# A change to a kernel

A Trainium2 kernel in Tile. Each change is traced through the code before it is run; then its result is given, and at the end why.

## The inputs

From the reference program:

~~~python
D_MODEL = 1024
BATCH = 1
SEQ = 256
DEPTH = 1
MEM_TOKENS = 256
EPS = 1e-6
MLA_HEADS = 8
MLA_NOPE = 64
MLA_ROPE = 32
MLA_V = 64
MLA_Q_RANK = 256
MLA_KV_RANK = 128
ROPE_BASE = 10000.0
Q_BLOCK = 128
HY_WIDTH = D_MODEL - MLA_HEADS * MLA_V
HY_ORDER = 2
HY_DIRS = 2
HY_BANDS = 16
HY_EMB = 1 + 2 * HY_BANDS
HY_FFN = 64
HY_TARGET = 1e-2
HY_FAST_PCT = 0.3
HY_SLOW_PCT = 1.5
OFF_Q = 0
OFF_KV = OFF_Q + MLA_Q_RANK
OFF_KR = OFF_KV + MLA_KV_RANK
OFF_HY = OFF_KR + MLA_ROPE
IN_COLS = OFF_HY + 3 * HY_WIDTH
MEM_HEADS = 4
MEM_HEAD_DIM = D_MODEL // MEM_HEADS
N_GROUPS = 4
EXPERTS_PER_GROUP = 8
TOP_K_IN_GROUP = 2
D_EXPERT = 256
D_MIX = D_MODEL
D_LRU = D_MIX // 2
D_ATTN = D_MIX - D_LRU
N_LRU_BLOCKS = 8
LRU_BLOCK = D_LRU // N_LRU_BLOCKS
CONV_WIDTH = 4
LRU_C = 8.0
N_HEADS = 8
HEAD_DIM = D_ATTN // N_HEADS
MOBA_BLOCK = 256
MOBA_TOPK = 3
Q_CHUNK = 32
REL_BUCKETS = 32
REL_MAX_DIST = 128
N_EXPERTS = N_GROUPS * EXPERTS_PER_GROUP
EXPERT_TOPK = 2
MOE_ROWS = 128
N_MOD = 6
def setup_inputs(seed=0):
    out = dict(first_inputs(seed))
    for name, value in second_inputs(seed + 1).items():
        if name != "x":
            out[name + "_2"] = value
    return out
def setup_inputs(seed=0):
    import zlib
    import numpy as np
    out = dict(_drawn_inputs(seed))
    spreads = {}
    factors = {'q_norm_g': 2.975,
     'hy_freq': 5.737,
     'attn_out_g': 3.166,
     'hy_out_g': 2.954,
     'cross_norm_g': 8.0,
     'mem_norm_g': 5.685,
     'ffn_norm_g': 3.702,
     'b_route_group': 7.656,
     'b_route_expert': 4.25,
     'final_norm_g': 20.798,
     'b_ada_2': 3.617,
     'conv_b_2': 8.0,
     'w_gate_a_2': 3.259,
     'b_gate_a_2': 64.0,
     'b_gate_x_2': 23.312,
     'rel_bias_2': 2.814,
     'norm_lru_g_2': 94.589,
     'norm_attn_g_2': 79.118,
     'ln1_b_2': 2.69,
     'b_router_group_2': 38.42,
     'b_router_expert_2': 60.756,
     'ln2_b_2': 2.76}
    for name, (base, spread) in spreads.items():
        noise = np.random.default_rng([zlib.crc32(name.encode()), seed]).standard_normal(out[name].shape)
        drawn = base * np.exp(spread * noise) if base else spread * noise
        out[name] = __import__('jax').numpy.asarray(drawn.astype(out[name].dtype))
    for name, factor in factors.items():
        out[name] = (out[name] * factor).astype(out[name].dtype)
    return out
~~~

## The kernel

This version passes the check below. Parts that the changes do not touch are left out, as marked.

~~~python
import math
from contextlib import ExitStack
import numpy as np
import concourse.bass as bass
import concourse.tile as tile
from concourse import mybir
F32 = mybir.dt.float32
F32R = mybir.dt.float32r
BF16 = mybir.dt.bfloat16
I32 = mybir.dt.int32
AF = mybir.ActivationFunctionType
ALU = mybir.AluOpType
AX = mybir.AxisListType
PSUM = bass.MemoryType.PSUM
P = 128
S = 256
D = 1024
TT = S // P
KD = D // P
EPS = 1e-6
MODS = (0, 1, 2, 3, 4, 5)
GATES = (2, 5)
LN_EPS = 1e-5
HY = 512
NE = 32
ALPHA = 2.0 ** 0.25
PC = {}
def _pc_layout():
    off = 0
    def add(name, n):
        nonlocal off
        PC[name] = (off, n)
        off += n
    add("mixg", 8)
    add("memg", 8)
    add("crossg", 8)
    add("ffng", 8)
    add("ffngp", 8)
    add("qg", 2)
    add("kvg", 1)
    add("convw0", 12)
    add("convw1", 12)
    add("convw2", 12)
    add("convb", 12)
    add("skip", 8)
    add("attng", 4)
    add("hyg", 4)
    add("hb1", 1)
    add("hf0", 1)
    add("hb2", 1)
    add("hf1", 1)
    add("negt", 2)
    add("c", 8)
    add("cw2", 16)
    add("cb2", 4)
    add("ba2", 4)
    add("bx2", 4)
    add("lam2", 4)
    add("nlru2", 4)
    add("nattn2", 4)
    for j in (0, 1, 3, 4):
        add(f"mod{j}", 8)
    for j in (3, 4):
        add(f"mod{j}p", 8)
    return off
NPC = _pc_layout()
CS = {"ident": (0, 128), "ones": (128, 128), "tri": (256, 128), "iota": (384, 128), "iota8": (512, 8), "onec": (520, 8),
      "iota1": (528, 128), "trii": (656, 32), "anti": (688, 128)}
NCS = 816
def _col(v):
    return np.ascontiguousarray(np.asarray(v).reshape(-1, P).T)
def _consts():
# ... lines 73 to 94 left out
    t = np.arange(S, dtype=np.float64)
    th = 2 * np.pi * np.mod(np.outer(t, 2 * np.arange(P) + 1), 1024) / 1024
    ff = np.concatenate([np.cos(th), -np.sin(th)], 1)
    ffp = np.ascontiguousarray(ff.reshape(P, 2, 2, P)).astype(f32)
# ... lines 99 to 116 left out
def _chunks_cols(w, width):
    k, c = w.shape[0] // P, w.shape[1]
    return np.ascontiguousarray(w.reshape(k, P, c // width, width).transpose(2, 1, 0, 3)).reshape(c // width, P, k * width)
def _chunks_rows(w, ks):
    k, c = w.shape[0] // P, w.shape[1]
    return np.ascontiguousarray(w.reshape(k // ks, ks, P, c).transpose(0, 2, 1, 3)).reshape(k // ks, P, ks * c)
def prep(inp):
# ... lines 124 to 131 left out
    def put(name, cols):
        o, n = PC[name]
        assert cols.shape[1] == n, name
        pc[: cols.shape[0], o : o + n] = cols
# ... lines 136 to 154 left out
    for j in (0, 1, 3, 4):
        put(f"mod{j}", _col(g["b_ada_2"][0].reshape(6, D)[j]))
    for j in (3, 4):
        put(f"mod{j}p", g["b_ada_2"][0].reshape(6, D)[j].reshape(P, 8))
    put("cw2", _col(g["conv_w_2"][0]))
    put("cb2", _col(g["conv_b_2"][0]))
# ... lines 161 to 190 left out
    def router(wg, we):
        r = np.concatenate([wg, we], 1)
        return np.ascontiguousarray(r.reshape(KD, P, 36).transpose(1, 0, 2))
# ... lines 194 to 204 left out
    a["wada"] = g["w_ada_2"][0].reshape(4, 2, P, 6, D).transpose(3, 0, 2, 1, 4).reshape(6, 4, P, 2048)
    a["bada"] = g["b_ada_2"].reshape(6, 4, 256)
    w2 = g["w_in_2"][0]
    a["win2"] = _chunks_cols(w2[:, :2048], 256)
    a["wv2"] = _chunks_rows(w2[:, 2048:], 4)
    def blockdiag(m):
        o = np.zeros((P, 4, P), np.float32)
        for n in range(8):
            r = (n % 2) * 64
            o[r : r + 64, n // 2, r : r + 64] = m[n]
        return o
# ... lines 216 to 222 left out
class Kern:
    def __init__(self, tc, d, ctx):
        self.tc, self.nc, self.d = tc, tc.nc, d
        self.cst = ctx.enter_context(tc.tile_pool(name="cst", bufs=1))
        self.sm = ctx.enter_context(tc.tile_pool(name="sm", bufs=2))
        self.psp = ctx.enter_context(tc.tile_pool(name="psp", bufs=1, space=PSUM))
        self.rings, self.turn, self.nsplit = [], 0, 0
    def open_ring(self, ctx, name, bufs, side="left"):
        pool = ctx.enter_context(self.tc.tile_pool(name=name, bufs=bufs, side=side, reuse_waits="tile"))
        ring = {"pool": pool, "used": [-1] * bufs, "next": 0, "name": name}
        self.rings.append(ring)
        ctx.callback(self.rings.remove, ring)
    def ps(self, name="ps"):
        return self.psp.tile([P, 512], F32, tag="ps", name=name, bufs=5)
    def pq(self, name):
        return self.psp.tile([P, 512], F32, tag="pq", name=name, bufs=3)
    def big(self, i, name, dt=F32):
        return self.cst.tile([P, 2048], dt, tag=f"b{i}", name=name)
    def tokens(self, b):
        return b.rearrange("p (t d) -> p t d", t=TT)
    def w(self, src, name="w", among=None, but=()):
        ring = min((r for r in self.rings if r["name"] in (among or r["name"]) and r["name"] not in but), key=lambda r: r["used"][r["next"]])
        ring["used"][ring["next"]] = self.turn
        ring["next"] = (ring["next"] + 1) % len(ring["used"])
        self.turn += 1
        t = ring["pool"].tile([P, 2048], F32, tag="w", name=name)
        n = src.shape[1]
        self.nc.sync.dma_start(t[:, :n], src)
        return t
    def c(self, name):
        o, n = CS[name]
        return self.cs[:, o : o + n]
    def p(self, name, i=0, n=1):
        o, _ = PC[name]
        return self.pc[:, o + i : o + i + n]
    def mm(self, out, lhsT, rhs, start, stop):
        return self.nc.tensor.matmul(out, lhsT, rhs, start=start, stop=stop)
    def mm3(self, out, lhsT, rhs, start, stop):
        (lh, ll), (rh, rl) = lhsT, rhs
        self.mm(out, lh, rh, start, False)
        self.mm(out, lh, rl, False, False)
        self.mm(out, ll, rh, False, stop)
    def tr(self, out, in_):
        n = in_.shape[0]
        return self.nc.tensor.transpose(out, in_, self.c("ident")[:n, :n])
    def rsqrt(self, src, mul, add, n, name):
        V = self.nc.vector
        v = self.sm.tile([P, n], F32, tag=f"rv{n}", name=name + "v")
        V.tensor_scalar(v, src, float(mul), float(add), ALU.mult, ALU.add)
        ih = self.sm.tile([P, n], I32, tag=f"ri{n}", name=name + "i")
        V.tensor_scalar(ih, v.bitcast(I32), 1, None, ALU.logical_shift_right)
        yi = self.sm.tile([P, n], I32, tag=f"ry{n}", name=name + "y", bufs=6)
        V.tensor_scalar(yi, ih, -1.0, 1597463007.0, ALU.mult, ALU.add)
        y = yi.bitcast(F32)
        a = self.sm.tile([P, n], F32, tag=f"ra{n}", name=name + "a")
        for _ in range(3):
            V.tensor_tensor(a, y, y, ALU.mult)
            V.scalar_tensor_tensor(a, a, -0.5, v, ALU.mult, ALU.mult)
            V.scalar_tensor_tensor(y, a, 1.5, y, ALU.add, ALU.mult)
        return y
    def bcast(self, ps_out, col):
        for t in range(TT):
            dg = self.sm.tile([P, P], F32, tag="diag", name="dg", bufs=2)
            self.nc.vector.tensor_scalar(dg, self.c("ident"), col[:, t : t + 1], None, ALU.mult)
            self.mm(ps_out[:, t * P : (t + 1) * P], self.c("ones"), dg, True, True)
    def sumsq(self, src, name):
        o = self.sm.tile([P, TT], F32, tag="ssq", name=name, bufs=4)
        for t in range(TT):
            j = self.sm.tile([P, D], BF16, tag="junk", name="junk", bufs=1)
            self.nc.scalar.activation(j, src[:, t, :], AF.Square, accum_out=o[:, t : t + 1])
        return o
    def colsum(self, out, sq):
        for t in range(TT):
            self.mm(out[:, t : t + 1], sq[:, t * P : (t + 1) * P], self.c("onec")[:, 0:1], True, True)
    def split(self, wt, half, pool):
        src = wt[:, half * 1024 : (half + 1) * 1024]
        hi, lo = (pool.tile([P, 1024], F32R, tag="w" + n, name="w" + n, bufs=3) for n in ("hi", "lo"))
        self.nc.scalar.copy(hi, src)
        self.nsplit += 1
        eng = self.nc.gpsimd if self.nsplit % 3 == 0 else self.nc.vector
        eng.tensor_tensor(lo, src, hi.bitcast(F32), ALU.subtract)
        return hi, lo
    def split_act(self, ps, hi, lo, scale, bias=None):
        A, V = self.nc.scalar, self.nc.vector
        if bias is None:
            A.activation(hi, ps, AF.Copy, scale=scale)
            V.scalar_tensor_tensor(lo, ps, scale, hi.bitcast(F32), ALU.mult, ALU.subtract)
        else:
            t = self.sm.tile([P, S], F32, tag="spl", name="spl", bufs=2)
            A.activation(t, ps, AF.Identity, scale=scale, bias=bias)
            V.tensor_copy(hi, t)
            V.tensor_tensor(lo, t, hi.bitcast(F32), ALU.subtract)
    def gemm_t(self, wt, src, pool):
        ph = self.ps()
        for half in range(2):
            hi, lo = (z.rearrange("p (k c) -> p k c", k=4) for z in self.split(wt, half, pool))
            for kk in range(4):
                k = 4 * half + kk
                for j in range(2):
                    cols = slice(j * P, (j + 1) * P)
                    self.mm3(ph[:, j * S : (j + 1) * S], (hi[:, kk, cols], lo[:, kk, cols]), (src[0][:, k, :], src[1][:, k, :]), k == 0 and j == 0, k == KD - 1 and j == 1)
        return ph
    def gemm_tok(self, srcT, wsrc, ks, pool, k0=0):
        pm = [[self.ps(f"pm{t}{n}") for n in range(2)] for t in range(TT)]
        for c, sw in enumerate(wsrc):
            wt = self.w(sw)
            for kk in range(2):
                hi, lo = self.split(wt, kk, pool)
                k = 2 * c + kk
                for t in range(TT):
                    toks = slice(t * P, (t + 1) * P)
                    for n in range(2):
                        cols = slice(n * 512, (n + 1) * 512)
                        self.mm3(pm[t][n], (srcT[0][:, k0 + k, toks], srcT[1][:, k0 + k, toks]), (hi[:, cols], lo[:, cols]), k == 0, k == ks - 1)
        return pm
    def softmax_rows(self, ps, out, scale=None):
        nc = self.nc
        pv = ps.rearrange("p (t k) -> p t k", t=TT)
        nm = self.sm.tile([P, TT], F32, tag="nm", name="nm", bufs=4)
# ... lines 342 to 344 left out
        sm = self.sm.tile([P, TT], F32, tag="smx", name="smx", bufs=4)
# ... lines 346 to 351 left out
    def probs_t(self, p, pt):
        ps = self.pq("pst")
        for kt in range(TT):
            for qt in range(TT):
                self.tr(ps[:, kt * S + qt * P : kt * S + (qt + 1) * P], p[:, qt, kt * P : (kt + 1) * P])
        self.nc.scalar.copy(pt.rearrange("p a b -> p (a b)"), ps)
    def halves(self, b):
        return b.rearrange("p (k t) -> p k t", k=KD)
    def phase_a(self, c1, c2, after_first_part):
        nc, d, tc = self.nc, self.d, self.tc
        V, A, G = nc.vector, nc.scalar, nc.gpsimd
        pl = c1.enter_context(tc.tile_pool(name="pa1", bufs=1))
        pr = c2.enter_context(tc.tile_pool(name="pa", bufs=1, side="right"))
        def L(shape, name, dt=F32, tag=None, bufs=1):
            return pl.tile(shape, dt, tag=tag or name, name=name, bufs=bufs)
        def R(shape, name, dt=F32, tag=None, bufs=1):
            return pr.tile(shape, dt, tag=tag or name, name=name, bufs=bufs)
        def big(i, name, dt=F32):
            return pr.tile([P, 2048], dt, tag=f"q{i}", name=name)
        zc = L([33, 384], "zc", tag="vv")
        zt, hw1, hw2 = zc[:, 0:256], zc[:, 256:320], L([64, 64], "hw2")
        xt = big(4, "xt")
        nc.sync.dma_start(xt, d["xt"].rearrange("p k t -> p (k t)"))
        for t, n in ((zt, "zt"), (hw1, "hw1"), (hw2, "hw2")):
            nc.scalar.dma_start(t, d[n])
        xt = self.halves(xt)
        xl, xh = (self.halves(self.big(i, n, F32R)) for i, n in ((1, "xl"), (2, "xh")))
        win = [self.w(d["win"][0])]
        nc.sync.dma_start(self.cs, d["cs"])
        win += [self.w(d["win"][1]), self.w(d["win"][2])]
        dec, hw3 = big(0, "dec"), big(2, "hw3")[:65, :]
        nc.sync.dma_start(hw3, d["hw3"])
        nc.sync.dma_start(dec, d["decay"].to_broadcast([P, 2048]))
        ff, gg = L([P, 2, 2, P], "ff"), L([P, 2, 2, P], "gg")
        rope = L([P, 3 * S], "rope")
        nc.sync.dma_start(ff, d["ff"])
        win.append(self.w(d["win"][3]))
        nc.sync.dma_start(rope, d["rope"])
        self.scratch = lambda name: L([P, 512], name, tag="od")
        self.ada, self.ada_tiles, self.ada_next = self.conditioning(), [], 0
        filler = self.filler
# ... lines 393 to 441 left out
        self.colsum(ps[:, 0:TT], sxk)
        rx = self.rsqrt(ps[:, 0:TT], 1.0 / D, EPS, TT, "rx")
        phs.append(self.gemm_t(win[1], xs, pr))
        rxb = L([P, S], "rxb")
# ... lines 446 to 450 left out
        hyena_in(1, 10, phs[1])
        nc.sync.dma_start(gg, d["gg"])
        nc.sync.dma_start(self.x, d["x"].rearrange("(t p) d -> p t d", p=P))
        self.router_weights()
        self.bias_rows(pl)
# ... lines 456 to 506 left out
        rx2 = self.sm.tile([P, TT], F32, name="rx2")
        V.tensor_tensor(rx2, rx, rx, ALU.mult)
        vq = self.sm.tile([P, 4], F32, name="vq")
        V.scalar_tensor_tensor(vq[:, 0:2], pcol[:, 0:2], 0.5, rx2, ALU.mult, ALU.mult)
        V.tensor_tensor(vq[:, 2:4], pcol[:, 2:4], rx2, ALU.mult)
        rqk = self.rsqrt(vq, 1.0 / P, EPS, 4, "rqk")
        rq = self.sm.tile([P, TT], F32, name="rq")
        V.scalar_tensor_tensor(rq, rqk[:, 0:2], 96.0 ** -0.5, rx, ALU.mult, ALU.mult)
        rkv = self.sm.tile([P, TT], F32, name="rkv")
# ... lines 516 to 518 left out
        def squares(src_ps, key, first):
            q = L([P, S], "sqt", bufs=2)
            if first:
                accs[key] = L([P, S], "sqa" + key, tag="tkr" if key == "h" else "rxb")
                A.activation(accs[key], src_ps, AF.Square)
            else:
                A.activation(q, src_ps, AF.Square)
                G.tensor_tensor(accs[key], accs[key], q, ALU.add)
# ... lines 527 to 604 left out
        mraw, sqm = mm_[:, 0], mm_[:, 1]
        nc.sync.dma_start(mraw, d["memt"].rearrange("p k t -> p (k t)"))
        memt = self.halves(mraw)
        def scores(h):
            ph = self.pq("psc")
            for t in range(TT):
                self.mm(ph[:, t * S : (t + 1) * S], qt[:, h, t * P : (t + 1) * P], kt[:, h, :], True, True)
            e = R([P, TT, S], "e", bufs=3)
            self.softmax_rows(ph, e)
            return e
        def flip(e):
            pt = R([P, TT * S], "pt", bufs=3).rearrange("p (a b) -> p a b", a=TT)
            self.probs_t(e, pt)
            return pt
        def values(h, pts):
            po = self.pq("po")
            for k in range(TT):
                for j in range(2):
                    self.mm(po[64 * j : 64 * j + 64, :S], vv[:, k, (h + j) * 64 : (h + j + 1) * 64], pts[j][:, k, :], k == 0, k == 1)
            squares(po[:, :S], "a", h == 0)
            self.split_act(po[:, :S], mixh[:, h // 2, :], mixl[:, h // 2, :], self.p("attng", h // 2))
        def memory():
            A.activation(sqm, mraw, AF.Square)
            V.tensor_reduce(sms, sqm.rearrange("p (k t) -> p t k", k=KD), AX.X, ALU.add)
            for k in range(KD):
                g = self.p("memg", k)
                A.activation(mh[:, k, :], memt[:, k, :], AF.Copy, scale=g)
                V.scalar_tensor_tensor(ml[:, k, :], memt[:, k, :], g, mh[:, k, :].bitcast(F32), ALU.mult, ALU.subtract)
# ... lines 633 to 645 left out
        self.colsum(pcol[:, 0:2], sms)
        rm = self.rsqrt(pcol[:, 0:2], 1.0 / D, EPS, TT, "rm")
        pb = self.ps()
        self.bcast(pb, rm)
# ... lines 650 to 653 left out
        self.colsum(pcol[:, 2:4], accs["a"])
        rha = self.rsqrt(pcol[:, 0:4], 1.0 / HY, EPS, 4, "rha")
        def project(half, r):
            pm = self.gemm_tok((mixh, mixl), [d["wout"][2 * half + c] for c in range(2)], 4, pr, 4 * half)
            for t in range(TT):
                for n in range(2):
                    xs_ = self.x[:, t, n * 512 : (n + 1) * 512]
                    V.scalar_tensor_tensor(xs_, pm[t][n], r[:, t : t + 1], xs_, ALU.mult, ALU.add)
        mk = self.halves(big(2, "mk"))
        def mem_keys(c):
            ph = self.gemm_t(self.w(d["wmk"][c]), (mh, ml), pr)
            V.tensor_tensor(mk[:, 2 * c : 2 * c + 2, :], ph.rearrange("p (j t) -> p j t", j=2),
                            rmb.rearrange("p (j t) -> p j t", j=1).broadcast_to([P, 2, S]), ALU.mult)
# ... lines 667 to 673 left out
        mem_keys(3)
        rc = self.rsqrt(self.sumsq(self.x, "sx1"), 1.0 / D, EPS, TT, "rc")
        rc16 = self.sm.tile([P, TT], F32, name="rc16")
        V.tensor_scalar(rc16, rc, 1.0 / 16.0, None, ALU.mult)
        self.transposed(self.x, lambda k: (xh[:, k, :], xl[:, k, :]), lambda k: (self.p("crossg", k), None))
        mv = big(0, "mv").rearrange("p (t d) -> p t d", t=TT)
        pm = self.gemm_tok((mh, ml), [d["wmv"][c] for c in range(4)], KD, pr)
        for t in range(TT):
            for n in range(2):
                A.activation(mv[:, t, n * 512 : (n + 1) * 512], pm[t][n], AF.Copy, scale=rm[:, t : t + 1])
        mq = self.halves(big(1, "mq"))
        oh_ = self.halves(big(3, "oh", F32R))
        ol_ = self.halves(big(4, "ol", F32R))
        def queries(c):
            ph = self.gemm_t(self.w(d["wmq"][c]), (xh, xl), pr)
            A.copy(mq[:, 2 * c : 2 * c + 2, :].rearrange("p j t -> p (j t)"), ph)
        def cross_scores(h):
            ph = self.pq("psc")
            for t in range(TT):
                for k in range(2):
                    self.mm(ph[:, t * S : (t + 1) * S], mq[:, 2 * h + k, t * P : (t + 1) * P], mk[:, 2 * h + k, :], k == 0, k == 1)
            e = R([P, TT, S], "e", bufs=3)
            self.softmax_rows(ph, e, rc16)
            return e
        def cross_values(h, pt):
            po = self.pq("po")
            for j in range(2):
                for k in range(TT):
                    self.mm(po[:, j * S : (j + 1) * S], mv[:, k, h * 256 + j * P : h * 256 + (j + 1) * P], pt[:, k, :], k == 0, k == 1)
            hi, lo = (z[:, 2 * h : 2 * h + 2, :].rearrange("p j t -> p (j t)") for z in (oh_, ol_))
            A.copy(hi, po)
            V.tensor_tensor(lo, po, hi.bitcast(F32), ALU.subtract)
        queries(0)
        queries(1)
        e = cross_scores(0)
        pm = None
        for h in range(4):
            if h + 2 < 4:
                queries(h + 2)
            pt = flip(e)
            if h < 3:
                e = cross_scores(h + 1)
            cross_values(h, pt)
        pm = self.gemm_tok((oh_, ol_), [d["wmo"][c] for c in range(4)], KD, pr)
        for t in range(TT):
            for n in range(2):
                xs_ = self.x[:, t, n * 512 : (n + 1) * 512]
                V.tensor_tensor(xs_, pm[t][n], xs_, ALU.add)
    def transposed(self, src, dst, affine, plain=None):
        A = self.nc.scalar
        for kk in range(4):
            ph = self.ps()
            for j in range(2):
                for t in range(TT):
                    k = 2 * kk + j
                    self.tr(ph[:, j * S + t * P : j * S + (t + 1) * P], src[:, t, k * P : (k + 1) * P])
            for j in range(2):
                k = 2 * kk + j
                g, b = affine(k)
                pj = ph[:, j * S : (j + 1) * S]
                if plain is None:
                    hi, lo = dst(k)
                    self.split_act(pj, hi, lo, g, b)
                elif b is None:
                    A.activation(plain(k), pj, AF.Copy, scale=g)
                else:
                    A.activation(plain(k), pj, AF.Identity, scale=g, bias=b)
    def conditioning(self):
        nc, d = self.nc, self.d
        G = nc.gpsimd
        sc = self.cst.tile([P, KD], F32, name="sc")
        nc.scalar.activation(sc, self.p("c", 0, 8), AF.Silu)
        self.modd = self.tc.dram_tile([6, D], F32, name="modd")
        cz = self.cst.tile([P, KD, 32], F32, name="cz")
        G.memset(cz, 0.0)
        G.tensor_copy(cz[:, :, 0], sc)
        yield
        for j in MODS:
            pm = self.ps("pada")
            if j in GATES:
                bada = self.scratch("bada")
                nc.gpsimd.dma_start(bada[:4, :256], d["bada"][j])
            for k in range(KD):
                if k % 2 == 0:
                    wt = self.ada_tiles.pop(0)
                for q in range(4):
                    rows = slice(32 * q, 32 * q + 32)
                    if j in GATES and k == 0:
                        self.mm(pm[rows, :256], self.c("ident")[:4, q : q + 32], bada[:4, :256], True, False)
                    c0 = (k % 2) * D + q * 256
                    self.mm(pm[rows, :256], cz[:, k, :], wt[:, c0 : c0 + 256], j not in GATES and k == 0, k == KD - 1)
                if k in (1, 3, 5):
                    yield
            part = self.scratch("part")
            nc.scalar.copy(part[:, :256], pm[:, :256])
            nc.gpsimd.dma_start(self.modd[j : j + 1].rearrange("o (q n) -> (o q) n", q=4), part.rearrange("(q r) n -> q r n", r=32)[:, 0, :256])
            yield
    def ada_load(self, n):
        for _ in range(n):
            j, c = divmod(self.ada_next, 4)
            self.ada_next += 1
            self.ada_tiles.append(self.w(self.d["wada"][MODS[j], c]))
    def ada_run(self, n):
        for _ in range(n):
            next(self.ada)
    def filler(self, n):
        for _ in range(n):
            self.ada_load(1)
            self.ada_run(1)
    def mod(self, j):
        return self.modd[j : j + 1, :]
    def mod_cols(self, t, j, natural):
        src = self.mod(j)
        if natural:
            self.nc.sync.dma_start(t, src.rearrange("o (p k) -> (o p) k", k=KD))
        else:
            with self.nc.allow_non_contiguous_dma(reason="a thousand words"):
                self.nc.sync.dma_start(t, src.rearrange("o (k p) -> (o p) k", p=P))
        self.nc.vector.tensor_tensor(t, t, self.p(f"mod{j}p" if natural else f"mod{j}", 0, KD), ALU.add)
    def bias_rows(self, pool):
        nc, d = self.nc, self.d
        rel = pool.tile([33, 8], F32, name="rel")
        ohb = pool.tile([33, 384], F32, tag="od", name="ohb")
        nc.gpsimd.memset(rel[32:33, :], -1.0e30)
        nc.scalar.dma_start(rel[0:32, :], d["relb"])
        nc.scalar.dma_start(ohb, d["oh"])
        ph = self.ps()
        self.mm(ph[:8, :384], rel, ohb, True, True)
        bd = pool.tile([8, 384], F32, tag="sq", name="bd")
        nc.vector.tensor_copy(bd, ph[:8, :384])
        self.bdd = self.tc.dram_tile([8, 384], F32, name="bdd")
        nc.scalar.dma_start(self.bdd, bd)
    def before_b(self, pool):
        nc, d = self.nc, self.d
        V, A = nc.vector, nc.scalar
        def T(shape, name):
            return pool.tile(shape, F32, name=name)
        self.bda, self.bdx = T([P, 4, P], "bda"), T([P, 4, P], "bdx")
        nc.sync.dma_start(self.bda, d["bda"])
        nc.sync.dma_start(self.bdx, d["bdx"])
        self.fg = T([P, D], "fg")
        nc.sync.dma_start(self.fg, d["fg"].to_broadcast([P, D]))
        self.sh1, self.sc1 = T([P, KD], "sh1"), T([P, KD], "sc1")
        self.mod_cols(self.sh1, 0, False)
        self.mod_cols(self.sc1, 1, False)
        V.tensor_scalar(self.sc1, self.sc1, 1.0, None, ALU.add)
        base = self.bdd[0:8, 0:384]
        flip = self.big(1, "flip").rearrange("p (b h k) -> p b h k", b=2, h=8)
        for b, off in ((0, 0), (1, P)):
            nc.gpsimd.dma_start(flip[:, b], bass.AP(base.tensor, base.offset + off, [[1, P], [384, 8], [1, P]]))
        yield
        self.bt = T([P, 8, 2, P], "bt")
# ... lines 826 to 839 left out
        V.tensor_scalar(pl, s2, 1.0 / 19, 1.0 / 17, ALU.mult, ALU.add)
        for j in range(15, 0, -2):
            V.tensor_tensor(pl, pl, s2, ALU.mult)
            V.tensor_scalar(pl, pl, 1.0 / j, None, ALU.add)
        V.tensor_tensor(pl, pl, s_, ALU.mult)
        V.tensor_scalar(ab, ab, 0.0, None, ALU.max)
        V.scalar_tensor_tensor(pl, pl, 2.0, ab, ALU.mult, ALU.add)
        self.sn8 = T([P, 4], "sn8")
        V.tensor_scalar(self.sn8, pl, -8.0, None, ALU.mult)
    def stats(self, src, name):
        V = self.nc.vector
        mv = self.sm.tile([P, TT, 2], F32, tag="mv", name=name, bufs=2)
        for t in range(TT):
            st = self.sm.tile([P, 2, 6], F32, tag="bst", name="bst", bufs=2)
            for i in range(2):
                V.bn_stats(st[:, i, :], src[:, t, i * 512 : (i + 1) * 512])
            V.bn_aggr(mv[:, t, :], st)
        return mv
    def norm_affine(self, x, g, b):
        V = self.nc.vector
        mv = self.stats(x, "mva")
        for t in range(TT):
            V.scalar_tensor_tensor(x[:, t, :], x[:, t, :], mv[:, t, 0:1], g, ALU.subtract, ALU.mult)
        r = self.rsqrt(mv[:, :, 1], 1.0, LN_EPS, TT, "ln")
        for t in range(TT):
            V.scalar_tensor_tensor(x[:, t, :], x[:, t, :], r[:, t : t + 1], b, ALU.mult, ALU.add)
    def phase_b(self, poolx, pool):
        nc, d = self.nc, self.d
        V, A, G = nc.vector, nc.scalar, nc.gpsimd
        x, n = self.x, self.tokens(self.big(2, "nb"))
        bt, sn8 = self.bt, self.sn8
        def T(shape, name, dt=F32, tag=None, bufs=1):
            return pool.tile(shape, dt, tag=tag or name, name=name, bufs=bufs)
        def X(shape, name, dt=F32, tag=None, bufs=1):
            return poolx.tile(shape, dt, tag=tag or name, name=name, bufs=bufs)
        self.scratch = lambda name: T([P, 512], name, tag="thy", bufs=2)
        self.ada_load(4)
        sb = self.sm.tile([P, TT, 2], F32, name="sb")
        st = self.sm.tile([P, TT, 2, 6], F32, name="stb")
        for i in range(2):
            for t in range(TT):
                cols = slice(i * 512, (i + 1) * 512)
                (G if t else V).tensor_tensor(n[:, t, cols], x[:, t, cols], self.fg[:, cols], ALU.mult)
                j = self.sm.tile([P, 512], BF16, tag="junk", name="junk", bufs=1)
                A.activation(j, x[:, t, cols], AF.Square, accum_out=sb[:, t, i : i + 1])
                V.bn_stats(st[:, t, i, :], n[:, t, cols])
        ss = self.sm.tile([P, TT], F32, name="ss")
        V.tensor_tensor(ss, sb[:, :, 0], sb[:, :, 1], ALU.add)
        r = self.rsqrt(ss, 1.0 / D, EPS, TT, "rb")
        mv = self.sm.tile([P, TT, 2], F32, tag="mv", name="mvb", bufs=2)
        for t in range(TT):
            V.bn_aggr(mv[:, t, :], st[:, t])
        va = self.sm.tile([P, TT], F32, name="va")
        V.tensor_tensor(va, mv[:, :, 1], r, ALU.mult)
        V.tensor_tensor(va, va, r, ALU.mult)
        f = self.rsqrt(va, 1.0, LN_EPS, TT, "rb2")
        V.tensor_tensor(f, f, r, ALU.mult)
        ra = self.sm.tile([P, TT], F32, name="ra")
        V.tensor_scalar(ra, r, ALPHA, None, ALU.mult)
        for t in range(TT):
            A.activation(x[:, t, :], n[:, t, :], AF.Copy, scale=ra[:, t : t + 1])
            V.tensor_scalar(n[:, t, :], n[:, t, :], mv[:, t, 0:1], f[:, t : t + 1], ALU.subtract, ALU.mult)
        uh, ul = self.halves(self.big(1, "uh", F32R)), T([P, KD, S], "ul", F32R)
        self.ada_run(4)
        self.transposed(n, lambda k: (uh[:, k, :], ul[:, k, :]), lambda k: (self.sc1[:, k : k + 1], self.sh1[:, k : k + 1]))
        def gemm_t(c):
            return self.gemm_t(self.w(d["win2"][c]), (uh, ul), pool)
        xc = T([P, 4, S], "xc")
        for c in range(2):
            ph = gemm_t(c)
            up = T([P, 2, 259], "bup", bufs=2)
            G.memset(up[:, :, 0:3], 0.0)
            A.copy(up[:, :, 3:259], ph.rearrange("p (j t) -> p j t", j=2))
            for j in range(2):
                i = 2 * c + j
                A.activation(xc[:, i, :], up[:, j, 3:259], AF.Identity, scale=self.p("cw2", 12 + i), bias=self.p("cb2", i))
                for q in range(3):
                    V.scalar_tensor_tensor(xc[:, i, :], up[:, j, q : q + 256], self.p("cw2", 4 * q + i), xc[:, i, :], ALU.mult, ALU.add)
        rg, ig = T([P, 4, S], "rg"), T([P, 4, S], "ig")
        for i in range(4):
            ph = self.ps()
            self.mm(ph[:, :S], self.bda[:, i, :], xc[:, i, :], True, True)
            self.mm(ph[:, S:], self.bdx[:, i, :], xc[:, i, :], True, True)
            A.activation(rg[:, i, :], ph[:, :S], AF.Sigmoid, bias=self.p("ba2", i))
            A.activation(ig[:, i, :], ph[:, S:], AF.Sigmoid, bias=self.p("bx2", i))
        av, th = T([P, 4, S], "av"), T([P, 4, S], "th")
        V.tensor_tensor(rg, rg, sn8.rearrange("p (i o) -> p i o", o=1).broadcast_to([P, 4, S]), ALU.mult)
        A.activation(th, rg, AF.Tanh, scale=-1.0)
        A.activation(av, rg, AF.Exp)
        G.tensor_tensor(rg, av, av, ALU.mult)
        V.scalar_tensor_tensor(th, rg, 1.0, th, ALU.add, ALU.mult)
        V.tensor_scalar(th, th, 2.0e-34, None, ALU.max)
        A.activation(th, th, AF.Sqrt)
        G.tensor_tensor(ig, ig, xc, ALU.mult)
        V.tensor_tensor(ig, ig, th, ALU.mult)
        hs = T([P, 4, S], "hs", tag="xc")
        for i in range(4):
            V.tensor_tensor_scan(hs[:, i, :], av[:, i, :], ig[:, i, :], 0.0, ALU.mult, ALU.add)
        qk = X([P, 2, 4, S], "qk")
        for m in range(2):
            for c in range(2):
                ph = gemm_t(4 + 2 * m + c)
                V.tensor_copy(qk[:, m, 2 * c : 2 * c + 2, :].rearrange("p j t -> p (j t)"), ph)
# ... lines 943 to 958 left out
        def squares(src, key, first_):
            if first_:
                accs[key] = X([P, S], "bsq" + key)
                A.activation(accs[key], src, AF.Square)
            else:
                q = X([P, S], "bsqt", bufs=2)
                A.activation(q, src, AF.Square)
                G.tensor_tensor(accs[key], accs[key], q, ALU.add)
        def scores(h):
            i, j = divmod(h, 2)
            rows = slice(64 * j, 64 * j + 64)
            qh, kh = qk[rows, 0, i, :], qk[rows, 1, i, :]
            ph = self.pq("psc")
            self.mm(ph[:, 0 : 2 * P], qh[:, P:], kh, True, True)
            self.mm(ph[:, 2 * P : 3 * P], qh[:, 0:P], kh[:, 0:P], True, True)
            e = T([P, 3 * P], "be", bufs=2)
            V.scalar_tensor_tensor(e[:, : 2 * P], ph[:, : 2 * P], 0.125, bt[:, h].rearrange("p b k -> p (b k)"), ALU.mult, ALU.add)
            V.scalar_tensor_tensor(e[:, 2 * P :], ph[:, 2 * P : 3 * P], 0.125, bt[:, h, 1, :], ALU.mult, ALU.add)
            nm = self.sm.tile([P, TT], F32, tag="nm", name="nm", bufs=4)
            sm = self.sm.tile([P, TT], F32, tag="smx", name="smx", bufs=4)
            parts = ((0, slice(2 * P, 3 * P)), (1, slice(0, 2 * P)))
            for t, cols in parts:
                V.tensor_reduce(nm[:, t : t + 1], e[:, cols], AX.X, ALU.max, negate=True)
                A.activation(e[:, cols], e[:, cols], AF.Exp, bias=nm[:, t : t + 1], accum_out=sm[:, t : t + 1])
            V.reciprocal(sm, sm)
            for t, cols in parts:
                V.tensor_scalar(e[:, cols], e[:, cols], sm[:, t : t + 1], None, ALU.mult)
            return e
        def flip(e):
            pst = self.pq("bpt")
            for b, s_ in enumerate((2, 0, 1)):
                self.tr(pst[:, b * P : (b + 1) * P], e[:, s_ * P : (s_ + 1) * P])
            pt = T([P, 3 * P], "bpts", bufs=3)
            A.copy(pt, pst[:, : 3 * P])
            return pt
        def values(i, pts):
            po = self.pq("bpo")
            for j in range(2):
                h = 2 * i + j
                o = po[64 * j : 64 * j + 64, :]
                self.mm(o[:, 0:S], vv[:, 0, h * 64 : h * 64 + 64], pts[j][:, 0 : 2 * P], True, False)
                self.mm(o[:, P:S], vv[:, 1, h * 64 : h * 64 + 64], pts[j][:, 2 * P : 3 * P], False, True)
            squares(po[:, :S], "a", i == 0)
            self.split_act(po[:, :S], mgh[:, 4 + i, :], mgl[:, 4 + i, :], self.p("nattn2", i))
        def project(half, r):
            pm = self.gemm_tok((mgh, mgl), [d["wout2"][2 * half + c] for c in range(2)], 4, pool, 4 * half)
            for t in range(TT):
                for q in range(2):
                    cols = slice(q * 512, (q + 1) * 512)
                    y = T([P, 512], "thy", bufs=2)
                    V.scalar_tensor_tensor(y, pm[t][q], r[:, t : t + 1], g1[:, cols], ALU.mult, ALU.mult)
                    G.tensor_tensor(x[:, t, cols], x[:, t, cols], y, ALU.add)
        for c in range(2):
            ph = gemm_t(2 + c)
            A.activation(gy[:, 2 * c : 2 * c + 2, :].rearrange("p j t -> p (j t)"), ph, AF.Gelu_apprx_tanh)
        g1 = T([P, D], "g1")
        nc.sync.dma_start(g1, self.mod(2).to_broadcast([P, D]))
        e, pts = scores(0), []
        for h in range(8):
            nxt = scores(h + 1) if h < 7 else None
            self.filler(1)
            pts.append(flip(e))
            e = nxt
            if h % 2:
                values(h // 2, pts[h - 1 :])
            if h == 2:
                V.tensor_tensor(hs, hs, gy, ALU.mult)
                for i in range(4):
                    squares(hs[:, i, :], "l", i == 0)
                    self.split_act(hs[:, i, :], mgh[:, i, :], mgl[:, i, :], self.p("nlru2", i))
                pcol = self.ps("bcol")
                self.colsum(pcol[:, 0:2], accs["l"])
                rl = self.rsqrt(pcol[:, 0:2], 1.0 / 512, LN_EPS, 2, "rl")
        project(0, rl)
        self.router2()
        pcol = self.ps("bcol")
        self.colsum(pcol[:, 0:2], accs["a"])
        ra = self.rsqrt(pcol[:, 0:2], 1.0 / 512, LN_EPS, 2, "rr")
        project(1, ra)
        self.filler(4)
        ln1g, ln1b = T([P, D], "ln1g", tag="ig"), T([P, D], "ln1b", tag="av")
        nc.sync.dma_start(ln1g, d["ln1g"].to_broadcast([P, D]))
        nc.sync.dma_start(ln1b, d["ln1b"].to_broadcast([P, D]))
        self.norm_affine(x, ln1g, ln1b)
        mv = self.stats(x, "mvn")
        r = self.rsqrt(mv[:, :, 1], 1.0, LN_EPS, TT, "ln2")
        self.n = self.tokens(self.big(2, "nm"))
        for t in range(TT):
            V.tensor_scalar(self.n[:, t, :], x[:, t, :], mv[:, t, 0:1], r[:, t : t + 1], ALU.subtract, ALU.mult)
    def last(self, out):
        nc, x = self.nc, self.x
        V = nc.vector
        for i in range(2):
            for t in range(TT):
                cols = slice(i * 512, (i + 1) * 512)
                (nc.gpsimd if t else V).tensor_tensor(self.acc[:, t, cols], self.acc[:, t, cols], self.g2[:, cols], ALU.mult)
                V.scalar_tensor_tensor(x[:, t, cols], x[:, t, cols], ALPHA, self.acc[:, t, cols], ALU.mult, ALU.add)
        self.norm_affine(x, self.ln2g, self.ln2b)
        o = out.rearrange("(t p) d -> p t d", p=P)
        for t in range(TT):
            nc.sync.dma_start(o[:, t], x[:, t])
    def moe(self, n, r, acc, wr, br, weights, gp, bp, spare, apart, during):
        nc, d = self.nc, self.d
        V, A, G = nc.vector, nc.scalar, nc.gpsimd
        fresh = acc is None
        with ExitStack() as ctx:
            pool = ctx.enter_context(self.tc.tile_pool(name="moe", bufs=1, side="right", reuse_waits="tile"))
            def T(shape, name, dt=F32, tag=None, bufs=1):
                return pool.tile(shape, dt, tag=tag or name, name=name, bufs=bufs)
            def bc(ap, shape):
                return ap.broadcast_to(shape)
            def load(pair):
                return [[self.w(d[m][2 * pair + e], but=apart if pair == NE // 2 - 1 else ()) for e in range(2)] for m in weights]
            ahead = [load(0), load(1)]
            work = during()
            nt = self.halves(self.big(1, "nt"))
            for kk in range(4):
                ph = self.ps()
                for j in range(2):
                    for t in range(TT):
# ... lines 1079 to 1094 left out
            def s4(name, *shape):
                return T([P, TT, *shape], name)
            def first(diff, io, name):
                sh = [P, TT, diff.shape[2]]
                cand = s4(name + "c", sh[2])
                V.scalar_tensor_tensor(cand, diff, 0.0, bc(io.rearrange("p (o e) -> p o e", o=1), sh), ALU.is_equal, ALU.mult)
                mn = s4(name + "m", 1)
                V.tensor_reduce(mn, cand, AX.X, ALU.min)
                oh = s4(name + "o", sh[2])
                V.tensor_tensor(oh, cand, bc(mn, sh), ALU.is_equal)
                return oh
# ... lines 1106 to 1134 left out
            def spread(src, name):
                o = T([P, TT, NE], name)
                for t in range(TT):
                    V.tensor_tensor(o[:, t].rearrange("p (g e) -> p g e", g=4),
                                    bc(go[:, t, :].rearrange("p (g o) -> p g o", o=1), [P, 4, 8]),
                                    bc(src[:, t, :].rearrange("p (o e) -> p o e", o=1), [P, 4, 8]), ALU.mult)
                return o
# ... lines 1142 to 1144 left out
            self.mm(pr[:, 0:32], tri, me[:, 0], True, True)
            self.mm(pr[:, 32:64], ones, me[:, 0], True, False)
            self.mm(pr[:, 32:64], tri, me[:, 1], False, True)
            for t in range(TT):
                self.mm(pr[:32, 64:65], me[:, t], self.c("onec")[:, 0:1], t == 0, t == 1)
# ... lines 1150 to 1174 left out
            def gather(oh, xe, width):
                per = 512 // width
                for kk in range(0, KD, per):
# ... lines 1178 to 1185 left out
                    for k in range(kk, kk + per):
                        g, pk = gp[:, k : k + 1], pg_[:, (k - kk) * width : (k - kk + 1) * width]
                        if k % 2 and bp is None:
                            A.activation(xe[:, k, :], pk, AF.Copy, scale=g)
                        elif k % 2:
# ... lines 1191 to 1193 left out
                        else:
                            V.tensor_scalar(xe[:, k, :], pk, g, bp[:, k : k + 1], ALU.mult, ALU.add)
            def back(ohw, rows, tag=""):
                pst = self.pq("pst")
                for t in range(TT):
                    self.tr(pst[:rows, t * P : (t + 1) * P], ohw[:, t, :])
                s = T([P, S], "s" + tag, F32R, bufs=1 if tag else 2)
                V.tensor_scalar(s[:rows], pst[:rows, :S], 0.0, None, ALU.is_gt)
                ws = T([P, 1], "ws", bufs=3)
                V.tensor_reduce(ws[:rows], pst[:rows, :S], AX.X, ALU.add)
                return s, ws
            def hidden(xe, gu, ws, rows, tag=""):
                pgu = self.ps("pgu")
                for part, ws_ in enumerate(gu):
# ... lines 1208 to 1211 left out
                sl = T([P, 256], "sl")
                A.activation(sl[:rows], pgu[:rows, 0:256], AF.Silu)
                hw = T([P, 2, P], "hw" + tag, bufs=1 if tag else 2)
                V.scalar_tensor_tensor(hw[:rows], pgu[:rows, 256:512].rearrange("p (q j) -> p j q", j=2), ws[:rows],
                                       sl[:rows].rearrange("p (q j) -> p j q", j=2), ALU.mult, ALU.mult)
                return hw
            first_add = [fresh, fresh]
            def scatter(hw, down, s, rows):
                pt = self.pq("pht")
                for j in range(2):
                    self.tr(pt[:, j * P : j * P + rows], hw[:rows, j, :])
                ht = T([P, 2, P], "ht", bufs=2)
                A.copy(ht[:, :, :rows], pt[:, :256].rearrange("p (j s) -> p j s", j=2)[:, :, :rows])
                pys = []
                for half in range(2):
                    py = self.ps("py")
# ... lines 1228 to 1232 left out
                for half, py in enumerate(pys):
                    cols = slice(half * 512, half * 512 + 512)
                    yh = T([P, 512], "yh", F32R, bufs=3)
                    yl = T([P, 512], "yl", F32R, bufs=2)
                    A.copy(yh[:rows], py[:rows])
                    V.tensor_tensor(yl[:rows], py[:rows], yh[:rows].bitcast(F32), ALU.subtract)
                    for t in range(TT):
                        pa = self.pq("pacc")
                        self.mm(pa, s[:rows, t * P : (t + 1) * P], yh[:rows], True, False)
                        self.mm(pa, s[:rows, t * P : (t + 1) * P], yl[:rows], False, True)
                        if first_add[half]:
                            V.tensor_copy(acc[:, t, cols], pa)
                        else:
                            V.tensor_tensor(acc[:, t, cols], pa, acc[:, t, cols], ALU.add)
                    first_add[half] = False
            i4 = bc(iota1[:, 0:64].rearrange("p (o s) -> p o s", o=1), [P, 4, 64])
            def prepare(quad):
                oh = T([P, TT, S], "oh", F32R, bufs=2)
                ohw = T([P, TT, S], "ohw", bufs=2)
                for t in range(TT):
                    e4 = rank[:, t, 4 * quad : 4 * quad + 4].rearrange("p (e o) -> p e o", o=1)
                    w4 = we[:, t, 4 * quad : 4 * quad + 4].rearrange("p (e o) -> p e o", o=1)
                    V.tensor_tensor(oh[:, t].rearrange("p (e s) -> p e s", e=4), i4, bc(e4, [P, 4, 64]), ALU.is_equal)
                    G.tensor_tensor(ohw[:, t].rearrange("p (e s) -> p e s", e=4), oh[:, t].bitcast(F32).rearrange("p (e s) -> p e s", e=4), bc(w4, [P, 4, 64]), ALU.mult)
                xe = T([P, KD, S], "xe") if quad % 2 == 0 else xodd
                gather(oh, xe, S)
                return xe, ohw
            def static_pair(xe, ohw, wts, j):
                s, ws = back(ohw[:, :, j * P : (j + 1) * P], P)
                return hidden(xe[:, :, j * P : (j + 1) * P], wts[:2], ws, P), wts[2], s, P
            def overflow(v, among, tag=""):
                oh = T([P, TT, 64], "oh", F32R, bufs=2)
                ohw = T([P, TT, 64], "ohv")
                for t in range(TT):
# ... lines 1267 to 1270 left out
                    V.tensor_scalar(oh[:, t], ohw[:, t], 0.0, None, ALU.is_gt)
                ev = nc.sync.value_load(ovi[0:1, v : v + 1], min_val=0, max_val=31)
                wts = [[self.w(d[m][bass.ds(ev, 1)].rearrange("o p n -> (o p) n"), among=among)] for m in weights]
                xe = T([P, KD, 64], "xe")
# ... lines 1275 to 1313 left out
            for pair in range(NE // 2):
# ... lines 1315 to 1318 left out
                cur = static_pair(xe, ohw, wts, j)
                if j == 0 and quad + 1 < NE // 4:
                    nxt = prepare(quad + 1)
                if todo is not None:
# ... lines 1323 to 1341 left out
def build(tc, d, out, stop=None):
    nc = tc.nc
    with ExitStack() as ctx:
        K = Kern(tc, d, ctx)
        T = lambda shape, name: K.cst.tile(shape, F32, name=name)
        K.cs, K.pc = T([P, NCS], "cs"), T([P, NPC], "pc")
        K.x = T([P, TT, D], "x")
        nc.sync.dma_start(K.pc, d["pc"])
        def pool(c, name, side="left"):
            return c.enter_context(tc.tile_pool(name=name, bufs=1, side=side, reuse_waits="tile"))
        def done(name):
            if stop == name:
                nc.sync.dma_start(out.rearrange("(t p) d -> p t d", p=P), K.x)
            return stop == name
        K.open_ring(ctx, "ring1", 4)
        cb, cm = ctx.enter_context(ExitStack()), ctx.enter_context(ExitStack())
        def after_first_part():
            K.open_ring(ctx2, "ring2", 3)
            K.pers = pool(cb, "pers")
            K.open_ring(cm, "ring3", 2)
        br = [T([P, 36], f"br{i}") for i in range(2)]
        wr = [T([P, KD, 36], f"wr{i}") for i in range(2)]
        def gained(w, g):
            nc.vector.tensor_tensor(w, w, g.rearrange("p (k o) -> p k o", o=1).broadcast_to([P, KD, 36]), ALU.mult)
        def router_weights():
            for i, sfx in enumerate(("", "2")):
                nc.gpsimd.dma_start(br[i], d["br" + sfx].to_broadcast([P, 36]))
                nc.gpsimd.dma_start(wr[i], d["wr" + sfx])
            gained(wr[0], K.p("ffng", 0, 8))
        K.router_weights = router_weights
# ... lines 1372 to 1376 left out
        K.open_ring(cm, "ring4", 3, "right")
        r = K.rsqrt(K.sumsq(K.x, "sf"), 1.0 / D, EPS, TT, "rf")
        def during():
            before = K.before_b(K.pers)
            next(before)
            yield
            next(before, None)
        K.mods = [K.cst.tile([P, KD], F32, name=n) for n in ("sh2", "sc2", "sh2p", "sc2p")]
        def router2():
            for t, (j, natural) in zip(K.mods, ((3, False), (4, False), (3, True), (4, True))):
                K.mod_cols(t, j, natural)
            sh2, sc2, sh2p, sc2p = K.mods
            for t in (sc2, sc2p):
                nc.vector.tensor_scalar(t, t, 1.0, None, ALU.add)
            ph = K.ps()
            for k in range(KD):
                K.mm(ph[0:1, 0:36], sh2[:, k : k + 1], wr[1][:, k, :], k == 0, k == KD - 1)
            row = K.sm.tile([1, 36], F32, name="srow")
            nc.vector.tensor_copy(row, ph[0:1, 0:36])
            K.mm(ph[:, 64:100], K.c("ones")[0:1, :], row, True, True)
            nc.vector.tensor_tensor(br[1], ph[:, 64:100], br[1], ALU.add)
            gained(wr[1], sc2)
# ... lines 1399 to 1411 left out
        K.g2, K.ln2g, K.ln2b = (mid.tile([P, D], F32, name=n) for n in ("g2", "ln2g", "ln2b"))
        def rows():
            for t, src in ((K.g2, K.mod(5)), (K.ln2g, d["ln2g"]), (K.ln2b, d["ln2b"])):
                nc.sync.dma_start(t, src.to_broadcast([P, D]))
            yield
        K.moe(K.n, None, None, wr[1], br[1], ("w1", "w3", "w2"), sc2p, sh2p, 1, ("ring5",), rows)
        K.last(out)
def kernel(**inputs):
    import concourse.bacc as bacc
    from concourse.bass_utils import run_bass_kernel_spmd
    arrays = prep(inputs)
    nc = bacc.Bacc("TRN2", target_bir_lowering=False, num_devices=1)
    d = {n: nc.dram_tensor(n, a.shape, F32, kind="ExternalInput").ap() for n, a in arrays.items()}
    out = nc.dram_tensor("out", (S, D), F32, kind="ExternalOutput").ap()
    with tile.TileContext(nc, schedule_with_timeline_sim=True) as tc:
        build(tc, d, out)
    r = run_bass_kernel_spmd(nc, [arrays], core_ids=[0])
    return r.results[0]["out"].reshape(1, S, D)
~~~

## The check

Each version is built for the chip and then run in the instruction-level simulator with its race detector on. The run must end, and the outputs must be finite and agree with the reference within bounds. A version can fail by a data race, a semaphore race, a deadlock, NaN or inf, wrong values, a read of memory that it has not written, or a refusal by the build. The simulator fills memory that was never written with NaN and refuses most reads of bytes that still belong to an earlier tile. Tile gives a tile its slot at its first write; tiles of one tag take their slots in the order in which the code first writes them, while other ready work may be reordered; a deadlock over slots is found when the kernel is built.

## Change 1, to the kernel above

~~~diff
--- before.py
+++ after.py
@@ -18,7 +18,7 @@
 TT = S // P
 KD = D // P
 EPS = 1e-6
-MODS = (0, 1, 2, 3, 4, 5)
+MODS = (0, 1, 3, 2, 4, 5)
 GATES = (2, 5)
 LN_EPS = 1e-5
 HY = 512
@@ -750,16 +750,13 @@
         yield
         for j in MODS:
             pm = self.ps("pada")
-            if j in GATES:
-                bada = self.scratch("bada")
-                nc.gpsimd.dma_start(bada[:4, :256], d["bada"][j])
             for k in range(KD):
                 if k % 2 == 0:
                     wt = self.ada_tiles.pop(0)
                 for q in range(4):
                     rows = slice(32 * q, 32 * q + 32)
                     if j in GATES and k == 0:
-                        self.mm(pm[rows, :256], self.c("ident")[:4, q : q + 32], bada[:4, :256], True, False)
+                        self.mm(pm[rows, :256], self.c("ident")[:4, q : q + 32], self.bada[:4, :256], True, False)
                     c0 = (k % 2) * D + q * 256
                     self.mm(pm[rows, :256], cz[:, k, :], wt[:, c0 : c0 + 256], j not in GATES and k == 0, k == KD - 1)
                 if k in (1, 3, 5):
@@ -772,6 +769,9 @@
         for _ in range(n):
             j, c = divmod(self.ada_next, 4)
             self.ada_next += 1
+            if c == 0 and MODS[j] in GATES:
+                self.bada = self.scratch("bada")
+                self.nc.gpsimd.dma_start(self.bada[:4, :256], self.d["bada"][MODS[j]])
             self.ada_tiles.append(self.w(self.d["wada"][MODS[j], c]))
     def ada_run(self, n):
         for _ in range(n):
@@ -883,17 +883,16 @@
                 j = self.sm.tile([P, 512], BF16, tag="junk", name="junk", bufs=1)
                 A.activation(j, x[:, t, cols], AF.Square, accum_out=sb[:, t, i : i + 1])
                 V.bn_stats(st[:, t, i, :], n[:, t, cols])
-        ss = self.sm.tile([P, TT], F32, name="ss")
-        V.tensor_tensor(ss, sb[:, :, 0], sb[:, :, 1], ALU.add)
-        r = self.rsqrt(ss, 1.0 / D, EPS, TT, "rb")
+        v = self.sm.tile([P, 2 * TT], F32, name="vb")
+        ms, va = v[:, 0:TT], v[:, TT:]
+        V.tensor_tensor(ms, sb[:, :, 0], sb[:, :, 1], ALU.add)
+        V.tensor_scalar(ms, ms, 1.0 / D, EPS, ALU.mult, ALU.add)
         mv = self.sm.tile([P, TT, 2], F32, tag="mv", name="mvb", bufs=2)
         for t in range(TT):
             V.bn_aggr(mv[:, t, :], st[:, t])
-        va = self.sm.tile([P, TT], F32, name="va")
-        V.tensor_tensor(va, mv[:, :, 1], r, ALU.mult)
-        V.tensor_tensor(va, va, r, ALU.mult)
-        f = self.rsqrt(va, 1.0, LN_EPS, TT, "rb2")
-        V.tensor_tensor(f, f, r, ALU.mult)
+        V.scalar_tensor_tensor(va, ms, LN_EPS, mv[:, :, 1], ALU.mult, ALU.add)
+        rf = self.rsqrt(v, 1.0, 0.0, 2 * TT, "rb")
+        r, f = rf[:, 0:TT], rf[:, TT:]
         ra = self.sm.tile([P, TT], F32, name="ra")
         V.tensor_scalar(ra, r, ALPHA, None, ALU.mult)
         for t in range(TT):
@@ -1011,8 +1010,6 @@
         for c in range(2):
             ph = gemm_t(2 + c)
             A.activation(gy[:, 2 * c : 2 * c + 2, :].rearrange("p j t -> p (j t)"), ph, AF.Gelu_apprx_tanh)
-        g1 = T([P, D], "g1")
-        nc.sync.dma_start(g1, self.mod(2).to_broadcast([P, D]))
         e, pts = scores(0), []
         for h in range(8):
             nxt = scores(h + 1) if h < 7 else None
@@ -1029,6 +1026,8 @@
                 pcol = self.ps("bcol")
                 self.colsum(pcol[:, 0:2], accs["l"])
                 rl = self.rsqrt(pcol[:, 0:2], 1.0 / 512, LN_EPS, 2, "rl")
+        g1 = T([P, D], "g1")
+        nc.sync.dma_start(g1, self.mod(2).to_broadcast([P, D]))
         project(0, rl)
         self.router2()
         pcol = self.ps("bcol")
~~~

### Trace

1. The diff, hunk by hunk.
 - `MODS` becomes (0, 1, 3, 2, 4, 5). This is the order of conditioning groups, the `wada` index and the row of `modd` written.
 - `conditioning` drops its local `bada` tile and DMA. The bias matmul reads `self.bada[:4, :256]`.
 - `ada_load` allocates `self.bada` from `self.scratch` and starts its gpsimd DMA when `c == 0` and the group is a gate.
 - `phase_b` statistics: `ss` and a separate `va` become two halves of one [P, 4] tile `vb`. Two `rsqrt` calls with n=2 become one with n=4 (tags rv4, ri4, ry4, ra4).
 - The `g1` tile and its sync DMA from `self.mod(2)` move from before the head loop to after it.

2. Count of generator steps. The first `next` ends at the `yield` after `G.tensor_copy(cz[:, :, 0], sc)`. Each group then has four stops: k=1, k=3, k=5 and after the `part` store, and each stretch pops one tile. Six groups take 24 loads and 25 runs. `phase_b` prints `ada_load(4)`/`ada_run(4)`, eight `filler(1)` and one `filler(4)`, which is 16 loads and 16 runs. A 25th load would index `MODS[6]`, and a 26th run would raise StopIteration. `before_b` reads rows 0 and 1 before that, which needs 8 loads and 9 runs. So exactly 8 loads and 9 runs precede `phase_b`, whichever unprinted lines hold them.

3. Group by group under the new order. Positions 0 and 1 give mods 0 and 1, unchanged for `mod_cols(self.sh1, 0...)` and `mod_cols(self.sc1, 1...)`. Position 2 is now mod 3, loaded by `ada_load(4)` and finished by `ada_run(4)`. Position 3 is mod 2: tiles at h=0, 1, 2, 3, with the row stored at h=3. Position 4 is mod 4: h=4 to 7, stored at h=7. Position 5 is mod 5, from `filler(4)`.

4. Does any reader come before its row? Kept at its old place, `g1` would have read row 2 before h=3. It now follows the loop, after the h=3 store in code. `router2` reads rows 3 and 4 after `project(0, rl)`, and both were stored by h=7. `rows()` reads row 5 after `phase_b`. Each store goes to `self.modd[j : j + 1]` with j the mod number, so the row does not depend on position. The stores and the `g1` load are on different DMA queues, and the Trainium skill's DMA page says only a completion semaphore orders such a pair. `modd` is a tracked DRAM tile, and its write-to-read dependency supplies that wait. The order closes.

5. Weights and bias. `a["wada"]` is transposed with the mod axis first, and `d["wada"][MODS[j], c]` picks mod 3 for indices 8..11 and mod 2 for 12..15. Generator and loader both walk `MODS`, and `ada_tiles.pop(0)` is first in, first out. `bada` has shape (6, 4, 256) and `d["bada"][MODS[j]]` is [4, 256], matching `self.bada[:4, :256]`. Inside `ada_load`, `j` is a position and is translated through `MODS`. In the generator `j` is the mod itself. The two conventions agree. Mod 3 is no gate: its bias comes from `self.p("mod3")` and `self.p("mod3p")` in `mod_cols`.

6. Is `self.bada` written before use, and by the right load? Index 12: divmod gives (3, 0), `MODS[3]` = 2 is in `GATES`, so the tile and DMA appear at h=0. `ada_run(1)` of the same filler traces k=0 and its four bias matmuls. Index 20: (5, 0), mod 5, at the first trip of `filler(4)`, followed at once by its run. Indices 0, 4, 8 and 16 give mods 0, 1, 3, 4 and no tile. No second `bada` replaces the first before its reader. The attribute is first set at index 12, and the only earlier groups skip it through `j in GATES and k == 0`.

7. Which pool serves it? `self.scratch` was set in `phase_b` to tag "thy", bufs=2, before any gate load. Sequence of that tag: part(3), bada(2), part(2), part(4), four `y` of `project(0)`, four `y` of `project(1)`, bada(5), part(5). Could two slots lock? part(2) can take the slot of part(3), whose store is traced before the loop. part(4) can take the slot of bada(2), whose last readers are the k=0 matmuls at h=0. The `y` tiles free themselves at each `G.tensor_tensor`. bada(5) follows those adds and needs nothing later. No tile waits for a later one.

8. The bias matmul: `ident[:4, q : q + 32]` is K=4, M=32, output rows 32q..32q+31. Column 0 selects row q of `bada`, and the store picks row 0 of each 32. The first matmul has start=True, and the following one gets `j not in GATES and k == 0` = False, so it adds. For mod 3, start is True at k=0 in each quadrant. The Trainium skill's PSUM page puts the clear at bank × quadrant, so the four quadrants do not clear each other. All operands are F32 in SBUF, starting at partition 0.

9. PSUM slots. A `pada` bank is held across four fillers, mod 2 over h=0..3. At h=2 `pcol` takes a second of five "ps" banks. The loop calls no `gemm_tok`. `project(0)` starts with mod 4 finished, so its four banks fit. Before the loop, `gemm_t` runs with no group open. The pressure is the same for every order of `MODS`.

10. The statistics. Before: r = 1/sqrt(ss/D + EPS), f = r / sqrt(var·r² + LN_EPS). Dividing through by r: f = 1/sqrt(var + LN_EPS/r²), and 1/r² = ss/D + EPS = `ms`. The new line `V.scalar_tensor_tensor(va, ms, LN_EPS, mv[:, :, 1], ALU.mult, ALU.add)` gives ms·LN_EPS + var. That is the same quantity. EPS is added once, in `V.tensor_scalar(ms, ms, 1.0 / D, EPS...)`, and `rsqrt(v, 1.0, 0.0, ...)` adds nothing.

11. Are all four columns of `v` written before `rsqrt`? Columns 0:2 come from the add and the in-place scale, columns 2:4 from `va`, after both `bn_aggr` calls. The Trainium skill's VectorE page warns that DRAIN does not protect a same-engine read after write. These are tracked slices of a tile, so the waits are generated. `rf[:, 0:TT]` feeds `ra`, and `rf[:, TT:]` feeds `f[:, t : t + 1]`, two columns each. `ry4` has 6 buffers and no later n=4 call appears in the printed `phase_b`. The n=4 tags already exist through `rqk` and `rha`, and `vb` replaces `ss` and `va`, so growth is nil.

12. Precision: the bit trick with three Newton steps is relative, so a `va` of some hundreds times `ms` converges as the normalised value did. Positive `ms` keeps `va` positive.

13. `g1` as a name: `project` closes over it, and it is first called after the assignment. No printed line between old and new place reads it. Its tag is its own, bufs=1. On the sync queue the DMA waits for the mod 2 store, which needs tiles loaded earlier on that queue, while the `wout2` loads come later. No cycle forms. Lines 943 to 958 are left out, and no verdict rests on them.

14. Weighing. No race, slot cycle, unwritten read or wrong index was found. The riskiest new access is the `g1` read of row 2, now produced at h=3. It is closed by `nc.sync.dma_start(g1, self.mod(2).to_broadcast([P, D]))` standing after the loop. The next is `self.bada`, closed by load and run sharing one `filler`. The forecast is that the version meets the check.

Verdict before the run: it passes the check (chance of passing: 92 in 100).

### Result

The version passed the check.

## Why change 1 passed

A near version produced NaN or inf:

~~~text
NonfiniteError: modd_112 has 131072 nan elements, 100%
~~~

From that version to this one:

~~~diff
--- before.py
+++ after.py
@@ -1011,6 +1011,4 @@
             ph = gemm_t(2 + c)
             A.activation(gy[:, 2 * c : 2 * c + 2, :].rearrange("p j t -> p (j t)"), ph, AF.Gelu_apprx_tanh)
-        g1 = T([P, D], "g1")
-        nc.sync.dma_start(g1, self.mod(2).to_broadcast([P, D]))
         e, pts = scores(0), []
         for h in range(8):
@@ -1029,4 +1027,6 @@
                 self.colsum(pcol[:, 0:2], accs["l"])
                 rl = self.rsqrt(pcol[:, 0:2], 1.0 / 512, LN_EPS, 2, "rl")
+        g1 = T([P, D], "g1")
+        nc.sync.dma_start(g1, self.mod(2).to_broadcast([P, D]))
         project(0, rl)
         self.router2()
~~~

The easiest place to break was the read of `modd` row 2. With `MODS = (0, 1, 3, 2, 4, 5)`, the `ada_run(4)` of `phase_b` now finishes mod 3. Mod 2 is consumed by the fillers at h = 0 to 3, and its row is stored at h = 3. The near version kept `nc.sync.dma_start(g1, self.mod(2).to_broadcast([P, D]))` before the head loop, so no store of row 2 had yet been traced. Tile can only make a read wait for a write that comes earlier in the code, so the DMA read DRAM that was never written.

The message fits: `modd_112 has 131072 nan elements, 100%`, and 128 × 1024 = 131072 is exactly the [P, D] broadcast of one row. This version places the `g1` load after the loop and before `project(0, rl)`, so the store precedes it and the tracked dependency orders the two queues. The deciding rule comes from the code's order together with the simulator's NaN fill. In the kernel before the change, `MODS` had mod 2 third, so `ada_run(4)` completed row 2 before the old load.

The other moved read, `self.bada`, holds because its DMA is started in `ada_load` at `c == 0`, before the `ada_run` that reads it.

On a chip. No chip run of this version is shown, and a pass in the simulator leaves that open.

The trace in hindsight. The forecast was right. Step 4 decided it: it said `g1` at its old place "would have read row 2 before h=3", which is what the near version's NaN shows. The counts recompute: 24 loads and 25 runs, of which 16 and 16 are in `phase_b`; the `thy` sequence in step 7 and the algebra in step 10 also hold. Step 2's 8 loads and 9 runs before `phase_b` were inferred by subtraction, since some calls are unprinted. Step 12's "some hundreds times `ms`" rested on the unprinted base value of the final norm gain. The pass settles, for the simulator, the doubts over `thy` slots and the combined `rsqrt`.

To carry over. When a change reorders the groups a generator produces, find at which trip each DRAM row is now stored and check that every load of that row is written later in the code, because a tracked dependency cannot make a read wait for a store that follows it.
